# A change to a kernel

A Trainium2 kernel in raw Bass. Each change is traced through the code before it is run; then its result is given, and at the end why.

## The inputs

From the reference program:

~~~python
D_MODEL = 1024
BATCH = 1
SEQ = 2048
DEPTH = 1
HEAD_DIM = 64
N_HEADS_A = 8
N_HEADS_B = 8
WIDTH_A = N_HEADS_A * HEAD_DIM
WIDTH_B = N_HEADS_B * HEAD_DIM
MIX_WIDTH = WIDTH_A + WIDTH_B
IN_SIZES = (WIDTH_A, WIDTH_A, WIDTH_A, WIDTH_B, WIDTH_B, WIDTH_B, MIX_WIDTH)
IN_COLS = sum(IN_SIZES)
DILATED_CONFIGS = ((128, 1), (512, 4), (2048, 16))
BLK = 128
N_BUCKETS = 32
MAX_DISTANCE = 2048
LN_EPS = 1e-5
DEEPNORM_ALPHA = (2.0 * DEPTH) ** 0.25
DEEPNORM_BETA = (8.0 * DEPTH) ** -0.25
kernel_name = "hybrid_dilated_stickbreaking_deepnorm"
_drawn_inputs = setup_inputs
def setup_inputs(seed: int = 0) -> dict:
    key = jax.random.key(seed)
    ks = jax.random.split(key, 10)
    x = jax.random.normal(ks[0], (BATCH, SEQ, D_MODEL), jnp.float32)
    ln0_g = 1.0 + 0.02 * jax.random.normal(ks[1], (D_MODEL,), jnp.float32)
    ln0_b = 0.02 * jax.random.normal(ks[2], (D_MODEL,), jnp.float32)
    col_scale = np.ones((IN_COLS,), np.float32)
    offs = np.concatenate([[0], np.cumsum(IN_SIZES)])
    col_scale[offs[2]:offs[3]] = DEEPNORM_BETA
    col_scale[offs[5]:offs[6]] = DEEPNORM_BETA
    w_in = (jax.random.normal(ks[3], (DEPTH, D_MODEL, IN_COLS), jnp.float32)
            * (D_MODEL ** -0.5) * jnp.asarray(col_scale))
    w_out = (jax.random.normal(ks[4], (DEPTH, MIX_WIDTH, D_MODEL), jnp.float32)
             * (MIX_WIDTH ** -0.5) * DEEPNORM_BETA)
    b_out = 0.02 * jax.random.normal(ks[5], (DEPTH, D_MODEL), jnp.float32)
    ln_g = 1.0 + 0.02 * jax.random.normal(ks[6], (DEPTH, D_MODEL), jnp.float32)
    ln_b = 0.02 * jax.random.normal(ks[7], (DEPTH, D_MODEL), jnp.float32)
    rel_bias = 0.5 * jax.random.normal(ks[8], (N_BUCKETS, N_HEADS_A), jnp.float32)
    return {"x": x, "ln0_g": ln0_g, "ln0_b": ln0_b, "w_in": w_in, "w_out": w_out,
            "b_out": b_out, "ln_g": ln_g, "ln_b": ln_b, "rel_bias": rel_bias}
def setup_inputs(seed=0):
    import zlib
    import numpy as np
    out = dict(_drawn_inputs(seed))
    spreads = {}
    factors = {'ln0_b': 2.73, 'b_out': 3.228, 'ln_g': 2.74, 'ln_b': 2.868, 'rel_bias': 8.0}
    for name, (base, spread) in spreads.items():
        noise = np.random.default_rng([zlib.crc32(name.encode()), seed]).standard_normal(out[name].shape)
        drawn = base * np.exp(spread * noise) if base else spread * noise
        out[name] = __import__('jax').numpy.asarray(drawn.astype(out[name].dtype))
    for name, factor in factors.items():
        out[name] = (out[name] * factor).astype(out[name].dtype)
    return out
~~~

## The kernel

This version passes the check below. Parts that the changes do not touch are left out, as marked.

~~~python
from contextlib import ExitStack
import numpy as np
import concourse.bass as bass
from concourse import mybir
F32 = mybir.dt.float32
F32R = mybir.dt.float32r
ALU = mybir.AluOpType
ACT = mybir.ActivationFunctionType
T = 2048
D = 1024
DH = 64
HEADS = 8
WIDTH = HEADS * DH
IN_COLS = 6 * WIDTH + 2 * WIDTH
GATE_COL = 6 * WIDTH
P = 128
KD = D // P
TB = T // P
CH = 512
NCH = T // CH
QB = CH // P
DILATIONS = (1, 4, 16)
BAND = 128
N_BUCKETS = 32
MAX_DISTANCE = 2048
TOE = 3 * P
MASKED = -1e30
EPS = 1e-5
ALPHA = 2.0 ** 0.25
SCALE = DH ** -0.5
ROW = DH + 2
def at(it, per_turn, n):
    return it * per_turn + n
# ... lines 34 to 67 left out
class Memory:
    def __init__(self, nc, stack):
        self.nc, self.stack = nc, stack
    def sb(self, name, shape, dtype=F32):
        return self.stack.enter_context(self.nc.sbuf_tensor(name, shape, dtype))
    def ps(self, name, shape=(P, CH)):
        return self.stack.enter_context(self.nc.psum_tensor(name, list(shape), F32))
    def ring(self, name, n, shape, dtype=F32):
        return [self.sb(f"{name}{i}", shape, dtype) for i in range(n)]
    def banks(self, name, n):
        return [self.ps(f"{name}{i}") for i in range(n)]
    def sems(self, name, n):
        return [self.sem(f"{name}{i}") for i in range(n)]
    def sem(self, name):
        return self.stack.enter_context(self.nc.semaphore(name))
SEGMENTS = (("qk", 3 * WIDTH, 2 * WIDTH, 8), ("vb", 5 * WIDTH, 0, 4), ("va", 2 * WIDTH, 0, 4),
# ... lines 84 to 86 left out
def front_phase(nc, x, w_tiles, ln_g, ln_b, rel_bias, onehot, toe_d, qk_hi_d, qk_lo_d, gate_d, va_d, dv_d,
                vend_d, ident, mv, rstd, h_hi, h_lo):
    LEAD = 3
    STEPS = NCH * KD
    X_SLOTS, W_SLOTS, ST_SLOTS, ACC_SLOTS, T_SLOTS, V_SLOTS = 8, 3, 2, 4, 2, 2
    GROUPS = [(t, ch) for ch in range(NCH) for t in range(LEAD)]
    GROUPS += [(t, ch) for t in range(LEAD, W_TILES) for ch in range(NCH)]
    MAIN = LEAD * NCH
# ... lines 95 to 107 left out
    with ExitStack() as stack:
        m = Memory(nc, stack)
        x_sb = m.ring("x_sb", X_SLOTS, [P, D])
        stats = m.ring("stats", 2, [P, 12])
        neg_half = m.sb("neg_half", [P, 1])
        g_col = m.sb("g_col", [P, KD])
        b_col = m.sb("b_col", [P, KD])
        rb = m.sb("rb", [N_BUCKETS + 1, HEADS])
        w_raw = m.sb("w_raw", [P, KD, P])
        w_hi = m.ring("w_hi", W_SLOTS, [P, KD, P], F32R)
        w_lo = m.ring("w_lo", W_SLOTS, [P, KD, P], F32R)
        st = m.ring("st", ST_SLOTS, [P, 2 * CH])
        vt = m.ring("vt", 2, [P, CH + 2])
        tin = m.ring("tin", 2, [P, CH])
        vend = m.sb("vend", [P, 4, 2, TB])
        vend_t = m.sb("vend_t", [2 * TB, CH])
# ... lines 124 to 131 stand in the diff
        xh_done, tp_done = m.sem("xh_done"), m.sem("tp_done")
        full_done, hi_done, lo_done = m.sem("h_full_done"), m.sem("h_hi_done"), m.sem("h_lo_done")
        toe_mm, toe_out, toe_stored = m.sem("toe_mm"), m.sem("toe_out"), m.sem("toe_stored")
        w_loaded, w_hi_done, w_split = m.sem("w_loaded"), m.sem("w_hi_done"), m.sem("w_split")
        proj_done = m.sem("proj_done")
        first_done, second_done = m.sem("first_done"), m.sem("second_done")
        vt_done, tin_done, vtp_done = m.sem("vt_done"), m.sem("tin_done"), m.sem("vtp_done")
        vend_hi, vend_done, vend_tp, vend_copied = (m.sem("vend_hi"), m.sem("vend_done"), m.sem("vend_tp"),
                                                    m.sem("vend_copied"))
        vend_stored = m.sem("vend_stored")
        st_stored = m.sems("st_stored", ST_SLOTS)
# ... lines 143 to 148 stand in the diff
                if n >= X_SLOTS:
                    sp.wait_ge(tp_done, KD * ((n - X_SLOTS) // QB + 1))
# ... lines 151 to 159 stand in the diff
                cols = slice(ch * CH, (ch + 1) * CH)
                sp.wait_ge(second_done, n + 1)
                done = st_stored[n % ST_SLOTS]
                hi, lo = st[n % ST_SLOTS][:, 0:CH], st[n % ST_SLOTS][:, CH:2 * CH]
                if kind == "qk":
                    sp.dma_start(qk_hi_d[row:row + P, cols], hi).then_inc(done, 16)
                    sp.dma_start(qk_lo_d[row:row + P, cols], lo).then_inc(done, 16)
                elif kind == "gate":
                    sp.dma_start(gate_d[row:row + P, cols], lo).then_inc(done, 16)
                elif kind == "vb":
                    sp.dma_start(dv_d[cols, 2 * j:2 * j + 2, :].rearrange("(b p) h x -> p b (h x)", p=P),
                                 st[n % ST_SLOTS][:].rearrange("p (b y) -> p b y", b=QB)).then_inc(done, 16)
                else:
                    src = st[n % ST_SLOTS][:].rearrange("p (b h x) -> p b h x", b=QB, h=2)
                    for hh in range(2):
                        sp.dma_start(va_d[2 * j + hh, cols, :, :].rearrange("(b p) a d -> p b (a d)", p=P),
# ... lines 176 to 198 stand in the diff
                    for n in range(QB * (g + 1), QB * (g + 2)):
                        load_x(n)
                for n in range(LEAD * (g - 1), LEAD * g):
                    store(n)
            for n in range(LEAD * (NCH - 1), LEAD * NCH):
# ... lines 204 to 209 stand in the diff
                    store(n - 1)
                if n == VB_LAST + 3:
                    sp.wait_ge(vend_copied, 1)
                    for a in range(2):
                        sp.dma_start(vend_d[:, :, a, :],
                                     vend_t[a * TB:(a + 1) * TB, :].rearrange("b (h d) -> b h d", h=HEADS)) \
# ... lines 216 to 221 left out
        def _(pool):
            pool.memset(neg_half[:], -0.5).then_inc(rb_set, 1)
            pool.wait_ge(rb_set, 1)
            pool.memset(rb[:], MASKED).then_inc(rb_set, 1)
            pool.memset(ident[:], 0.0).then_inc(ident_step, 1)
            pool.wait_ge(ident_step, 1)
            pool.affine_select(out=ident[:], in_=ident[:], compare_op=ALU.not_equal, fill=1.0,
                               base=0, pattern=[[-1, P]], channel_multiplier=1) \
                .then_inc(ident_step, 1)
            for n in range(TB):
                pool.wait_ge(mv_done, n + 1)
                pool.tensor_scalar(rstd[:, n:n + 1], mv[:, n, 1:2], EPS, None, ALU.add) \
                    .then_inc(var_done, 1)
# ... lines 235 to 240 stand in the diff
                g, k = divmod(s, KD)
                if k == 0:
                    pe.wait_ge(xh_done, QB * (g + 1))
                if s >= T_SLOTS:
                    pe.wait_ge(lo_done, s - T_SLOTS + 1)
                for j in range(QB):
                    last = pe.transpose(tp[s % T_SLOTS][:, j * P:(j + 1) * P],
                                        x_sb[(QB * g + j) % X_SLOTS][:, k * P:(k + 1) * P], ident[:])
                last.then_inc(tp_done, 1)
            def products(n, k, last_of_group):
                t, ch = GROUPS[n]
                for a, (w, h) in enumerate(((w_hi, h_hi), (w_hi, h_lo), (w_lo, h_hi))):
                    last = pe.matmul(acc[n % ACC_SLOTS][:], w[w_slot(t)][:, k, :], h[ch][:, k, :],
                                     start=(k, a) == (0, 0), stop=(k, a) == (KD - 1, 2))
                if last_of_group:
                    last.then_inc(proj_done, 1)
# ... lines 257 to 263 left out
            def transpose_values(n):
                v = V_INDEX[n]
                pe.wait_ge(tin_done, v + 1)
                if v == 0:
                    pe.wait_ge(toe_out, 3)
# ... lines 269 to 277 left out
            for s in range(STEPS):
                g, k = divmod(s, KD)
                pe.wait_ge(lo_done, s + 1)
                for t in range(LEAD):
                    n = LEAD * g + t
                    if k == 0:
                        if g == 0:
                            pe.wait_ge(w_split, t + 1)
                        if n >= ACC_SLOTS:
                            wait_acc(n - ACC_SLOTS)
# ... lines 288 to 302 stand in the diff
                    pe.wait_ge(w_split, t + 1)
# ... lines 304 to 309 stand in the diff
                    pe.wait_ge(vend_done, 4 * NCH)
                    for j in range(4):
                        last = pe.transpose(tp[0][0:2 * TB, j * P:(j + 1) * P],
                                            vend[:, j, :, :].rearrange("p a b -> p (a b)"), ident[:])
                    last.then_inc(vend_tp, 1)
        @block.scalar
        def _(act):
            with nc.allow_non_contiguous_dma("two short vectors"):
                act.dma_start(g_col[:], ln_g.rearrange("(k p) -> p k", p=P)).then_inc(col_loaded, 16)
                act.dma_start(b_col[:], ln_b.rearrange("(k p) -> p k", p=P)).then_inc(col_loaded, 16)
            def high_w(t):
# ... lines 321 to 327 stand in the diff
                act.activation(tp[s % T_SLOTS][:], tp[s % T_SLOTS][:], ACT.Identity,
                               scale=g_col[:, k:k + 1], bias=b_col[:, k:k + 1]).then_inc(full_done, 1)
                act.wait_ge(full_done, s + 1)
                act.activation(h_hi[g][:, k, :], tp[s % T_SLOTS][:], ACT.Copy).then_inc(hi_done, 1)
            def first(n):
# ... lines 333 to 340 stand in the diff
                    dst = st[n % ST_SLOTS][:].bitcast(F32R).rearrange("p (q x) -> p q x", x=2 * DH)
                    src = vtp[v % V_SLOTS][:].rearrange("p (q d) -> p q d", d=DH)
                    act.activation(dst[:, :, 0:DH], src, ACT.Copy).then_inc(first_done, 1)
                    return
                act.wait_ge(proj_done, n + 1)
                hi = st[n % ST_SLOTS][:, 0:CH]
                if kind == "qk":
                    act.activation(hi.bitcast(F32R), acc[n % ACC_SLOTS][:], ACT.Copy).then_inc(first_done, 1)
                else:
                    act.activation(hi, acc[n % ACC_SLOTS][:], ACT.Sigmoid).then_inc(first_done, 1)
# ... lines 351 to 358 stand in the diff
                act.activation(vt[v % 2][:, 1:CH + 1], acc[n % ACC_SLOTS][:], ACT.Copy)
                act.activation(vt[(v + 1) % 2][:, 0:1], acc[n % ACC_SLOTS][:, CH - 1:CH], ACT.Copy) \
                    .then_inc(vt_done, 1)
            high_w(0)
            act.wait_ge(col_loaded, 32)
            for s in range(STEPS):
                g, k = divmod(s, KD)
# ... lines 366 to 376 stand in the diff
            high_w(LEAD)
            for n in range(LEAD * (NCH - 1), LEAD * NCH):
                first(n)
            for n in range(MAIN, len(GROUPS)):
# ... lines 381 to 383 left out
                if KIND[n] == "vb":
                    shifted(n)
                if n - 1 in V_INDEX:
# ... lines 387 to 392 stand in the diff
        @block.vector
        def _(dve):
            def moments(n):
                dve.wait_ge(x_loaded[n % X_SLOTS], 16 * (n // X_SLOTS + 1))
                for half in range(2):
                    last = dve.bn_stats(stats[n % 2][:, 6 * half:6 * half + 6],
# ... lines 399 to 401 left out
                dve.bn_aggr(mv[:, n, :], stats[n % 2][:]).then_inc(mv_done, 1)
            def normalise(n):
                dve.wait_ge(rstd_done, n + 1)
                dve.tensor_scalar(x_sb[n % X_SLOTS][:], x_sb[n % X_SLOTS][:], mv[:, n, 0:1],
# ... lines 406 to 412 stand in the diff
                dve.wait_ge(hi_done, s + 1)
                dve.tensor_tensor(h_lo[g][:, k, :], tp[s % T_SLOTS][:], h_hi[g][:, k, :].bitcast(F32),
                                  ALU.subtract).then_inc(lo_done, 1)
            def second(n):
                kind = KIND[n]
                dve.wait_ge(first_done, n + 1)
                if kind in ("vb", "va"):
                    v = V_INDEX[n]
                    dst = st[n % ST_SLOTS][:].rearrange("p (q x) -> p q x", x=2 * DH)
                    src = vtp[v % V_SLOTS][:].rearrange("p (q d) -> p q d", d=DH)
                    dve.tensor_tensor(dst[:, :, DH:2 * DH].bitcast(F32R), src, dst[:, :, 0:DH],
                                      ALU.subtract).then_inc(second_done, 1)
                    return
                hi, lo = st[n % ST_SLOTS][:, 0:CH], st[n % ST_SLOTS][:, CH:2 * CH]
                if kind == "qk":
                    last = dve.tensor_tensor(lo.bitcast(F32R), acc[n % ACC_SLOTS][:], hi, ALU.subtract)
                else:
                    last = dve.tensor_tensor(lo, acc[n % ACC_SLOTS][:], hi, ALU.mult)
                last.then_inc(second_done, 1)
            def out_of_acc(n):
# ... lines 433 to 440 stand in the diff
                    dve.wait_ge(proj_done, n + 1)
                    dve.tensor_copy(tin[v % 2][:], a[:]).then_inc(tin_done, 1)
                    return
# ... lines 444 to 452 left out
                else:
                    dve.tensor_tensor(tin[v % 2][:], vt[v % 2][:, 0:CH], a[:], ALU.subtract).then_inc(tin_done, 1)
                dve.wait_ge(vend_hi, v + 1)
                dve.tensor_tensor(vend[:, j, 1, ch * QB:(ch + 1) * QB].bitcast(F32R), last_rows, ends,
                                  ALU.subtract).then_inc(vend_done, 1)
# ... lines 458 to 491 left out
class HeadTiles:
    QK_LOADS = 5
    def __init__(self, nc, stack):
# ... lines 495 to 499 left out
        self.qk_loaded, self.bias_loaded = m.sems("a_qk_loaded", 2), m.sems("bias_loaded", 2)
    def qk_pieces(self, qk_hi_d, qk_lo_d, q, k, par, cols=slice(0, T)):
# ... lines 502 to 506 left out
        for dst, src in self.qk_pieces(qk_hi_d, qk_lo_d, head * DH, head * DH + WIDTH, par):
# ... lines 508 to 512 left out
def stick_phase(nc, heads, qk_hi_d, qk_lo_d, gate_d, dv_d, vend_d, toe_d, selector, mask, ident, y_d):
    TURN_HEADS = 2
    TURNS = HEADS // TURN_HEADS
    UNITS = [(par, g, c) for par in range(TURN_HEADS) for g in range(NCH) for c in range(g, -1, -1)]
    STEPS = len(UNITS) * QB
    GROUPS = TURN_HEADS * NCH
    W_SLOTS = 16
    TRANSPOSE_LAG, HIGH_LAG, LOW_LAG, VALUES_LAG = 7, 8, 8, 11
    Q_ROW, K_ROW = 2 * WIDTH, 3 * WIDTH
    with ExitStack() as stack:
# ... lines 523 to 528 left out
        W = m.ring("W", W_SLOTS, [P, CH])
# ... lines 530 to 546 left out
        av_done, low_copied, sum_done, y_done = (m.sem("b_av_done"), m.sem("o_low_copied"),
                                                 m.sem("y_sum_done"), m.sem("b_y_done"))
        QK, V, REST = HeadTiles.QK_LOADS, 2, HeadTiles.QK_LOADS + 1
        block = stack.enter_context(nc.Block())
# ... lines 551 to 586 left out
            def store(it, par, g):
                n = group_index(par, g)
                sp.wait_ge(y_done, 2 + at(it, GROUPS, n + 1))
                sp.dma_start(y_d[bass.ds(at(it, TURN_HEADS, par) * DH + WIDTH, DH), g * CH:(g + 1) * CH],
                             y_out[n % 2][:]).then_inc(y_stored[n % 2], 16)
# ... lines 592 to 613 left out
        def _(pool):
            pool.sem_inc(y_done, 2)
            pool.memset(zeros[:], 0.0).then_inc(pool_zeros_set, 1)
            pool.wait_ge(pool_zeros_set, 1)
            pool.memset(q_lo0[1][DH:P, :].bitcast(F32), 0.0).then_inc(pool_zeros_set, 1)
            pool.wait_ge(pool_zeros_set, 2)
            pool.wait_ge(sel_loaded, 16)
            pool.tensor_copy(sel[:], sel_f[:]).then_inc(sel_done, 1)
            pool.wait_ge(sel_done, 1)
            def apply_gate(it, par, g):
                n = group_index(par, g)
                if g == 0:
                    pool.wait_ge(rest_loaded[par], at(it, 16 * REST, 16 * REST))
                pool.wait_ge(sum_done, 2 + at(it, GROUPS, n + 1))
                pool.wait_ge(y_stored[n % 2], at(it, 16 * GROUPS // 2, 16 * (n // 2 + 1)))
                pool.tensor_tensor(y_out[n % 2][:], y_sum[n % 2][:], gate[par][:, g * CH:(g + 1) * CH],
                                   ALU.mult).then_inc(y_done, 1)
            def turn(it):
                for par in range(TURN_HEADS):
                    for g in range(NCH):
                        apply_gate(it, par, g)
            with pool.Fori(0, TURNS - 1) as it:
                turn(it)
            turn(TURNS - 1)
# ... lines 638 to 778 left out
def dilated_phase(nc, heads, qk_hi_d, qk_lo_d, gate_d, va_d, toe_d, ident, y_d):
    TURN_HEADS = 2
# ... lines 781 to 800 left out
    STEPS = TURN_HEADS * NB
# ... lines 802 to 811 left out
    with ExitStack() as stack:
# ... lines 813 to 841 left out
        sp_passed = m.sem("a_sp_passed")
        passed = m.sem("a_passed")
# ... lines 844 to 851 left out
        block = stack.enter_context(nc.Block())
# ... lines 853 to 1027 left out
        def _(dve):
# ... lines 1029 to 1053 left out
            def add_halves(it, par, bank, b):
                n = par * OBANKS + bank
                dve.wait_ge(low_copied, 2 + at(it, 2 * OBANKS, n + 1))
                src = o_ps[n % 2][:].rearrange("p (i a d) -> p i a d", i=4, a=2)
# ... lines 1058 to 1091 left out
            def merge_last(ch):
# ... lines 1093 to 1097 left out
                for c in range(3):
                    src = rows[1][:, 0, tiles, 0:DH] if c == 0 else moved[:, c - 1, tiles, 0:DH]
                    share = factor[:, c, tiles].unsqueeze(2).broadcast_to([P, 4, DH])
                    dve.tensor_tensor(out if c == 0 else part, src, share, ALU.mult).then_inc(last_step, 1)
# ... lines 1102 to 1135 left out
        def _(pool):
            def merge(it, par):
                h = at(it, 2, par)
                pool.wait_ge(weigh_done, h + 1)
                if par == 0:
                    pool.wait_ge(y_done, at(it, NCH, NCH))
                out = y_pos[:, :, par * DH:(par + 1) * DH]
                for c in range(3):
                    src = rows[par][:, 0, :, 0:DH] if c == 0 else moved[:, c - 1, :, 0:DH]
                    share = factor[:, c, :].unsqueeze(2).broadcast_to([P, TB, DH])
                    if c == 0:
                        pool.tensor_tensor(out, src, share, ALU.mult).then_inc(pool_step, 1)
                    else:
                        pool.tensor_tensor(term[:], src, share, ALU.mult).then_inc(pool_step, 1)
                        pool.wait_ge(pool_step, h * 4 + 2 * c)
                        last = pool.tensor_tensor(out, out, term[:], ALU.add)
                        if c == 1:
                            last.then_inc(pool_step, 1)
                            pool.wait_ge(pool_step, h * 4 + 3)
                        else:
                            last.then_inc(merged, 1)
            pool.sem_inc(merged, 1)
            with pool.Fori(0, PAIRS - 1) as it:
                merge(it, 0)
# ... lines 1160 to 1181 stand in the diff
        b_out_row = m.sb("b_out_row", [P, D])
        g_row, b_row = m.sb("g_row", [P, D]), m.sb("b_row", [P, D])
        stats = m.ring("stats4_", 2, [P, 12])
# ... lines 1185 to 1377 stand in the diff
    qk_lo_d = nc.dram_tensor("qk_lo_d", [4 * WIDTH, T], F32)
    gate_d = nc.dram_tensor("gate_d", [2 * WIDTH, T], F32)
    va_d = nc.dram_tensor("va_d", [HEADS, T, 2, DH], F32)
    dv_d = nc.dram_tensor("dv_d", [T, HEADS, 2 * DH], F32)
    vend_d = nc.dram_tensor("vend_d", [TB, HEADS, 2, DH], F32)
    y_d = nc.dram_tensor("y_d", [2 * WIDTH, T], F32)
    with ExitStack() as stack:
        ident = stack.enter_context(nc.sbuf_tensor("ident", [P, P], F32))
        mv = stack.enter_context(nc.sbuf_tensor("mv", [P, TB, 2], F32))
        rstd = stack.enter_context(nc.sbuf_tensor("rstd", [P, TB], F32))
# ... lines 1388 to 1397 left out
def lay_out(x, w_in):
    w = np.asarray(w_in)[0]
    cols = [w[:, c:c + tiles * P] for _, c, _, tiles in SEGMENTS]
    w = np.concatenate(cols, axis=1).reshape(KD, P, W_TILES, P)
    return np.ascontiguousarray(np.asarray(x)[0]), np.ascontiguousarray(w.transpose(2, 1, 0, 3))
def kernel(x, ln0_g, ln0_b, w_in, w_out, b_out, ln_g, ln_b, rel_bias):
    from concourse import bacc
    from concourse.bass_utils import run_bass_kernel_spmd
    x2, w_tiles = lay_out(x, w_in)
# ... lines 1407 to 1422 left out
~~~

## The check

Each version is built for the chip and then run in the instruction-level simulator with its race detector on. The run must end, and the outputs must be finite and agree with the reference within bounds. A version can fail by a data race, a semaphore race, a deadlock, NaN or inf, wrong values, a read of memory that it has not written, or a refusal by the build. The simulator fills memory that was never written with NaN and refuses most reads of bytes that still belong to an earlier tile.

## Change 1, to the kernel above

~~~diff
--- before.py
+++ after.py
@@ -124,8 +124,9 @@
         tp = m.banks("ln_tp", T_SLOTS)
         acc = m.banks("proj", ACC_SLOTS)
         vtp = m.banks("vtp", V_SLOTS)
+        toe_ps = (vtp[0], vtp[1], tp[0])
         x_loaded = m.sems("x_loaded", X_SLOTS)
-        col_loaded, rb_loaded, oh_loaded = m.sem("col_loaded"), m.sem("rb_loaded"), m.sem("oh_loaded")
+        col_loaded, toe_loaded = m.sem("col_loaded"), m.sem("toe_loaded")
         ident_step, rb_set = m.sem("ident_step"), m.sem("rb_set")
         stats_done, mv_done, var_done, rstd_done = (m.sem("stats_done"), m.sem("mv_done"), m.sem("var_done"),
                                                     m.sem("rstd_done"))
@@ -143,6 +144,10 @@
         block = stack.enter_context(nc.Block())
         def w_slot(t):
             return t % W_SLOTS
+        def raw_of(t):
+            if 0 < t < LEAD:
+                return x_sb[X_SLOTS - LEAD + t][:].rearrange("p (k c) -> p k c", k=KD)
+            return w_raw[:]
         @block.sync
         def _(sp):
             def load_x(n):
@@ -151,9 +156,9 @@
                 sp.dma_start(x_sb[n % X_SLOTS][:], x[n * P:(n + 1) * P, :]) \
                     .then_inc(x_loaded[n % X_SLOTS], 16)
             def load_w(t):
-                if t >= 1:
+                if t >= LEAD:
                     sp.wait_ge(w_split, t)
-                sp.dma_start(w_raw[:], w_tiles[t]).then_inc(w_loaded, 16)
+                sp.dma_start(raw_of(t), w_tiles[t]).then_inc(w_loaded, 16)
             def store(n):
                 t, ch = GROUPS[n]
                 kind, row, j = TILES[t]
@@ -176,23 +181,14 @@
                                      src[:, :, hh, :]).then_inc(done, 16)
             for n in range(4):
                 load_x(n)
-            load_w(0)
+            for t in range(LEAD):
+                load_w(t)
             load_x(4)
             load_x(5)
-            load_w(1)
+            sp.wait_ge(w_split, 2)
             load_x(6)
+            sp.wait_ge(w_split, 3)
             load_x(7)
-            load_w(2)
-            sp.wait_ge(rb_set, 2)
-            sp.dma_start(rb[0:N_BUCKETS, :], rel_bias).then_inc(rb_loaded, 16)
-            for c in range(3):
-                where = vt[c] if c < 2 else tin[0]
-                sp.dma_start(where[0:N_BUCKETS + 1, 0:TOE], onehot[:, c * TOE:(c + 1) * TOE]) \
-                    .then_inc(oh_loaded, 16)
-            for c in range(3):
-                sp.wait_ge(toe_out, c + 1)
-                src = st[c % 2][0:HEADS, (c // 2) * CH:(c // 2) * CH + TOE]
-                sp.dma_start(toe_d[c], src.unsqueeze(1).broadcast_to([HEADS, P, TOE])).then_inc(toe_stored, 16)
             load_w(LEAD)
             for g in range(1, NCH):
                 if g + 1 < NCH:
@@ -204,6 +200,13 @@
                 store(n)
             for n in range(MAIN, len(GROUPS)):
                 t, ch = GROUPS[n]
+                if n == MAIN:
+                    sp.wait_ge(rb_set, 2)
+                    sp.dma_start(rb[0:N_BUCKETS, :], rel_bias).then_inc(toe_loaded, 16)
+                    sp.wait_ge(tp_done, STEPS)
+                    for c in range(3):
+                        sp.dma_start(x_sb[c][0:N_BUCKETS + 1, 0:TOE], onehot[:, c * TOE:(c + 1) * TOE]) \
+                            .then_inc(toe_loaded, 16)
                 if ch == 1 and t + 1 < W_TILES:
                     load_w(t + 1)
                 if n > MAIN:
@@ -235,6 +238,11 @@
                 pool.wait_ge(var_done, n + 1)
                 pool.tensor_tensor(rstd[:, n:n + 1], rstd[:, n:n + 1], neg_half[:], ALU.pow) \
                     .then_inc(rstd_done, 1)
+            pool.wait_ge(toe_out, 3)
+            for c in range(3):
+                src = x_sb[3 + c][0:HEADS, 0:TOE]
+                pool.dma_start(toe_d[c], src.unsqueeze(1).broadcast_to([HEADS, P, TOE])).then_inc(toe_stored, 16)
+            pool.wait_ge(toe_stored, 16 * 3)
         @block.tensor
         def _(pe):
             def transposes(s):
@@ -288,15 +296,6 @@
                     products(n, k, k == KD - 1)
                 if s + T_SLOTS < STEPS:
                     transposes(s + T_SLOTS)
-                if s == 3:
-                    pe.wait_ge(rb_loaded, 16)
-                    pe.wait_ge(oh_loaded, 16 * 3)
-                    for c in range(3):
-                        where = vt[c] if c < 2 else tin[0]
-                        if c == 2:
-                            pe.wait_ge(toe_out, 1)
-                        pe.matmul(vtp[c % 2][0:HEADS, 0:TOE], rb[:], where[0:N_BUCKETS + 1, 0:TOE],
-                                  start=True, stop=True).then_inc(toe_mm, 1)
             for n in range(MAIN, len(GROUPS)):
                 t, ch = GROUPS[n]
                 if ch == 0:
@@ -304,6 +303,11 @@
                 wait_acc(n - ACC_SLOTS)
                 for k in range(KD):
                     products(n, k, k == KD - 1)
+                if n == MAIN + 3:
+                    pe.wait_ge(toe_loaded, 16 * 4)
+                    for c in range(3):
+                        pe.matmul(toe_ps[c][0:HEADS, 0:TOE], rb[:], x_sb[c][0:N_BUCKETS + 1, 0:TOE],
+                                  start=True, stop=True).then_inc(toe_mm, 1)
                 if n - 1 in V_INDEX:
                     transpose_values(n - 1)
                 if n == VB_LAST + 2:
@@ -321,7 +325,7 @@
                 act.wait_ge(w_loaded, 16 * (t + 1))
                 if t >= W_SLOTS:
                     act.wait_ge(proj_done, max(n for n, (u, _) in enumerate(GROUPS) if u == t - W_SLOTS) + 1)
-                act.activation(w_hi[w_slot(t)][:], w_raw[:], ACT.Copy).then_inc(w_hi_done, 1)
+                act.activation(w_hi[w_slot(t)][:], raw_of(t), ACT.Copy).then_inc(w_hi_done, 1)
             def normed(s):
                 g, k = divmod(s, KD)
                 act.wait_ge(tp_done, s + 1)
@@ -333,8 +337,6 @@
                 kind = KIND[n]
                 if n >= ST_SLOTS:
                     act.wait_ge(st_stored[n % ST_SLOTS], stored_by(n - ST_SLOTS))
-                else:
-                    act.wait_ge(toe_stored, 16 * 3)
                 if kind in ("vb", "va"):
                     v = V_INDEX[n]
                     act.wait_ge(vtp_done, v + 1)
@@ -351,8 +353,6 @@
             def shifted(n):
                 v = V_INDEX[n]
                 ch = GROUPS[n][1]
-                if v == 0:
-                    act.wait_ge(toe_mm, 3)
                 if v >= 1:
                     act.wait_ge(tin_done, v)
                 act.wait_ge(proj_done, n + 1)
@@ -366,11 +366,6 @@
                 normed(s)
                 if s in (0, 1):
                     high_w(s + 1)
-                if s in (3, 4, 5):
-                    c = s - 3
-                    act.wait_ge(toe_mm, c + 1)
-                    act.activation(st[c % 2][0:HEADS, (c // 2) * CH:(c // 2) * CH + TOE],
-                                   vtp[c % 2][0:HEADS, 0:TOE], ACT.Copy, scale=1.0 / SCALE).then_inc(toe_out, 1)
                 if g > 0 and k == 0:
                     for n in range(LEAD * (g - 1), LEAD * g):
                         first(n)
@@ -387,6 +382,11 @@
                     first(n - 1)
                 if n not in V_INDEX:
                     first(n)
+                if n == MAIN + 3:
+                    act.wait_ge(toe_mm, 3)
+                    for c in range(3):
+                        act.activation(x_sb[3 + c][0:HEADS, 0:TOE], toe_ps[c][0:HEADS, 0:TOE], ACT.Copy,
+                                       scale=1.0 / SCALE).then_inc(toe_out, 1)
                 if n == VB_LAST + 2:
                     act.wait_ge(vend_tp, 1)
                     act.activation(vend_t[:], tp[0][0:2 * TB, :], ACT.Copy).then_inc(vend_copied, 1)
@@ -406,7 +406,7 @@
                                   rstd[:, n:n + 1], ALU.subtract, ALU.mult).then_inc(xh_done, 1)
             def low_w(t):
                 dve.wait_ge(w_hi_done, t + 1)
-                dve.tensor_tensor(w_lo[w_slot(t)][:], w_raw[:], w_hi[w_slot(t)][:].bitcast(F32),
+                dve.tensor_tensor(w_lo[w_slot(t)][:], raw_of(t), w_hi[w_slot(t)][:].bitcast(F32),
                                   ALU.subtract).then_inc(w_split, 1)
             def low_h(s):
                 g, k = divmod(s, KD)
@@ -433,8 +433,6 @@
                 v = V_INDEX[n]
                 t, ch = GROUPS[n]
                 a = acc[n % ACC_SLOTS]
-                if v == 0:
-                    dve.wait_ge(toe_mm, 3)
                 if v >= 2:
                     dve.wait_ge(vtp_done, v - 1)
                 if KIND[n] == "va":
@@ -1160,22 +1158,18 @@
                 merge(it, 1)
             merge(PAIRS - 1, 0)
 def output_phase(nc, x, mv_all, rstd_all, y_d, w_out, ln0_g, ln0_b, b_out, ln_g, ln_b, out):
-    TURN_TILES = 2
-    W_SLOTS = 8
-    TURNS = TB // TURN_TILES
+    SLOTS = 4
     HALVES = D // CH
-    STEPS = TURN_TILES * HALVES
+    RAW = 4
     with ExitStack() as stack:
         m = Memory(nc, stack)
-        wo_raw = m.ring("wo_raw", W_SLOTS, [P, D])
+        wo_raw = m.ring("wo_raw", RAW, [P, D])
         wo_hi = m.sb("wo_hi", [P, KD, D], F32R)
         wo_lo = m.sb("wo_lo", [P, KD, D], F32R)
-        y_sb = m.ring("y_sb", 2, [P, KD, P])
-        y_hi = m.ring("y_hi", 2, [P, KD, P], F32R)
-        y_lo = m.ring("y_lo", 2, [P, KD, P], F32R)
-        x_sb = m.ring("x4_", 2, [P, D])
-        xh = m.ring("xh4_", 2, [P, D])
-        base = m.ring("base", 2, [P, D])
+        y_sb = m.ring("y_sb", SLOTS, [P, KD, P])
+        y_hi = m.ring("y_hi", SLOTS, [P, KD, P], F32R)
+        y_lo = m.ring("y_lo", SLOTS, [P, KD, P], F32R)
+        base = m.ring("base", SLOTS, [P, D])
         u = m.ring("u", 2, [P, D])
         res = m.ring("res", 2, [P, D])
         g_res, b_res = m.sb("g_res", [P, D]), m.sb("b_res", [P, D])
@@ -1185,193 +1179,180 @@
         mv = m.ring("mv4_", 2, [P, 2])
         rstd = m.ring("rstd4_", 2, [P, 1])
         neg_half = m.sb("neg_half4", [P, 1])
-        acc = m.banks("out_ps", STEPS)
-        wo_loaded = m.sems("wo_loaded", W_SLOTS)
-        y_loaded, x_loaded = m.sems("y4_loaded", 2), m.sems("x4_loaded", 2)
+        acc = m.banks("out_ps", SLOTS * HALVES)
+        wo_loaded = m.sems("wo_loaded", RAW)
+        y_loaded, x_loaded = m.sems("y4_loaded", SLOTS), m.sems("x4_loaded", SLOTS)
         res_rows_loaded, out_rows_loaded = m.sem("res_rows_loaded"), m.sem("out_rows_loaded")
         rows_scaled, rows_ready, neg_half_set = m.sem("rows_scaled"), m.sem("rows_ready"), m.sem("neg_half4_set")
         wo_hi_done, wo_split = m.sem("wo_hi_done"), m.sem("wo_split")
         y_hi_done, y_split = m.sem("y_hi_done"), m.sem("y_split")
-        xh_ready = m.sem("xh4_ready")
         base_step, base_done = m.sem("base_step"), m.sem("base_done")
         mm_done, sum_done, stats_done, mv_done = (m.sem("out_mm_done"), m.sem("u_done"),
                                                   m.sem("stats4_done"), m.sem("mv4_done"))
         var_done, rstd_done, norm_step, res_done = (m.sem("var4_done"), m.sem("rstd4_done"),
                                                     m.sem("norm_step"), m.sem("res_done"))
-        passed, pool_passed, sp_passed = m.sem("passed4_"), m.sem("pool_passed4_"), m.sem("sp_passed4_")
         stored = m.sems("out_stored", 2)
         block = stack.enter_context(nc.Block())
         @block.sync
         def _(sp):
-            def load_y(n, j):
-                sp.dma_start(y_sb[j][:], y_d[:, bass.ds(n * P, P)].rearrange("(k p) t -> p k t", p=P)) \
-                    .then_inc(y_loaded[j], 16)
-            def load_x(n, j):
-                sp.dma_start(x_sb[j][:], x[bass.ds(n * P, P), :]).then_inc(x_loaded[j], 16)
-            load_y(0, 0)
-            for k in range(KD):
-                if k >= W_SLOTS:
-                    sp.wait_ge(wo_split, k - W_SLOTS + 1)
-                sp.dma_start(wo_raw[k % W_SLOTS][:], w_out[k * P:(k + 1) * P, :]) \
-                    .then_inc(wo_loaded[k % W_SLOTS], 16)
-            load_y(1, 1)
+            def load_y(n):
+                if n >= SLOTS:
+                    sp.wait_ge(y_split, n - SLOTS + 1)
+                sp.dma_start(y_sb[n % SLOTS][:], y_d[:, n * P:(n + 1) * P].rearrange("(k p) t -> p k t", p=P)) \
+                    .then_inc(y_loaded[n % SLOTS], 16)
+            def load_x(n):
+                if n >= SLOTS:
+                    sp.wait_ge(sum_done, HALVES * (n - SLOTS + 1))
+                sp.dma_start(base[n % SLOTS][:], x[n * P:(n + 1) * P, :]).then_inc(x_loaded[n % SLOTS], 16)
+            def load_wo(k):
+                if k >= RAW:
+                    sp.wait_ge(wo_split, k - RAW + 1)
+                sp.dma_start(wo_raw[k % RAW][:], w_out[k * P:(k + 1) * P, :]).then_inc(wo_loaded[k % RAW], 16)
+            def store(n):
+                sp.wait_ge(res_done, n + 1)
+                sp.dma_start(out[n * P:(n + 1) * P, :], res[n % 2][:]).then_inc(stored[n % 2], 16)
+            load_y(0)
+            load_wo(0)
+            load_y(1)
+            load_wo(1)
+            load_y(2)
+            load_y(3)
+            for k in range(2, KD):
+                load_wo(k)
             for row, src in ((g_res, ln0_g), (b_res, ln0_b), (b_out_row, b_out)):
                 sp.dma_start(row[:], src.partition_broadcast(P)).then_inc(res_rows_loaded, 16)
-            load_x(0, 0)
-            load_x(1, 1)
+            for n in range(SLOTS):
+                load_x(n)
+            for n in range(SLOTS, 2 * SLOTS):
+                load_y(n)
             for row, src in ((g_row, ln_g), (b_row, ln_b)):
                 sp.dma_start(row[:], src.partition_broadcast(P)).then_inc(out_rows_loaded, 16)
-            with sp.Fori(0, TURNS - 1) as it:
-                for j in range(TURN_TILES):
-                    n = at(it, TURN_TILES, j)
-                    sp.wait_ge(y_split, n + 1)
-                    sp.sem_inc(sp_passed, 1)
-                    sp.wait_ge(xh_ready, n + 1)
-                    load_y(n + TURN_TILES, j)
-                    load_x(n + TURN_TILES, j)
+            for n in range(TB):
+                if n + SLOTS < TB:
+                    load_x(n + SLOTS)
+                if n + 2 * SLOTS < TB:
+                    load_y(n + 2 * SLOTS)
+                store(n)
+            for i in range(2):
+                sp.wait_ge(stored[i], 16 * TB // 2)
         @block.gpsimd
         def _(pool):
-            pool.sem_inc(base_done, 2)
             pool.memset(neg_half[:], -0.5).then_inc(neg_half_set, 1)
             pool.wait_ge(neg_half_set, 1)
-            pool.wait_ge(rows_ready, 1)
-            def make_base(it, j):
-                n = at(it, TURN_TILES, j)
-                pool.wait_ge(xh_ready, n + 1)
-                pool.wait_ge(sum_done, at(it, STEPS, 2 * (j + 1)))
-                pool.tensor_tensor(base[j][:], xh[j][:], g_res[:], ALU.mult).then_inc(base_step, 1)
-                pool.wait_ge(base_step, n + 1)
-                pool.tensor_tensor(base[j][:], base[j][:], b_res[:], ALU.add).then_inc(base_done, 1)
-            def make_rstd(it, j):
-                n = at(it, TURN_TILES, j)
+            for n in range(TB):
                 pool.wait_ge(mv_done, n + 1)
-                pool.sem_inc(pool_passed, 1)
-                pool.tensor_scalar(rstd[j][:], mv[j][:, 1:2], EPS, None, ALU.add).then_inc(var_done, 1)
+                pool.tensor_scalar(rstd[n % 2][:], mv[n % 2][:, 1:2], EPS, None, ALU.add).then_inc(var_done, 1)
                 pool.wait_ge(var_done, n + 1)
-                pool.tensor_tensor(rstd[j][:], rstd[j][:], neg_half[:], ALU.pow).then_inc(rstd_done, 1)
-            make_base(0, 0)
-            with pool.Fori(0, TURNS - 1) as it:
-                make_base(it, 1)
-                make_rstd(it, 0)
-                make_base(at(it, 1, 1), 0)
-                make_rstd(it, 1)
-            make_base(TURNS - 1, 1)
-            make_rstd(TURNS - 1, 0)
-            make_rstd(TURNS - 1, 1)
+                pool.tensor_tensor(rstd[n % 2][:], rstd[n % 2][:], neg_half[:], ALU.pow).then_inc(rstd_done, 1)
+        @block.tensor
+        def _(pe):
+            def products(n, k):
+                for half in range(HALVES):
+                    if k == 0 and n >= SLOTS:
+                        pe.wait_ge(sum_done, HALVES * (n - SLOTS) + half + 1)
+                    cols = slice(half * CH, (half + 1) * CH)
+                    for a, (y, w) in enumerate(((y_hi, wo_hi), (y_hi, wo_lo), (y_lo, wo_hi))):
+                        last = pe.matmul(acc[(n % SLOTS) * HALVES + half][:], y[n % SLOTS][:, k, :], w[:, k, cols],
+                                         start=(k, a) == (0, 0), stop=(k, a) == (KD - 1, 2))
+                    if k == KD - 1:
+                        last.then_inc(mm_done, 1)
+            for k in range(KD):
+                pe.wait_ge(wo_split, k + 1)
+                for n in range(SLOTS):
+                    if k == 0:
+                        pe.wait_ge(y_split, n + 1)
+                    products(n, k)
+            for n in range(SLOTS, TB):
+                pe.wait_ge(y_split, n + 1)
+                for k in range(KD):
+                    products(n, k)
         @block.scalar
         def _(act):
             def high_wo(k):
-                act.wait_ge(wo_loaded[k % W_SLOTS], 16 * (k // W_SLOTS + 1))
-                act.activation(wo_hi[:, k, :], wo_raw[k % W_SLOTS][:], ACT.Copy).then_inc(wo_hi_done, 1)
-            def high_y(it, j):
-                n = at(it, TURN_TILES, j)
-                act.wait_ge(y_loaded[j], at(it, 16, 16))
-                act.wait_ge(sum_done, at(it, STEPS, 2 * (j + 1)))
-                act.activation(y_hi[j][:], y_sb[j][:], ACT.Copy).then_inc(y_hi_done, 1)
-            act.sem_inc(stored[0], 16)
-            act.sem_inc(stored[1], 16)
-            high_y(0, 0)
-            for k in range(KD):
+                act.wait_ge(wo_loaded[k % RAW], 16 * (k // RAW + 1))
+                act.activation(wo_hi[:, k, :], wo_raw[k % RAW][:], ACT.Copy).then_inc(wo_hi_done, 1)
+            def high_y(n):
+                act.wait_ge(y_loaded[n % SLOTS], 16 * (n // SLOTS + 1))
+                if n >= SLOTS:
+                    act.wait_ge(mm_done, HALVES * (n - SLOTS + 1))
+                act.activation(y_hi[n % SLOTS][:], y_sb[n % SLOTS][:], ACT.Copy).then_inc(y_hi_done, 1)
+            high_y(0)
+            high_wo(0)
+            high_y(1)
+            high_wo(1)
+            high_y(2)
+            high_y(3)
+            for k in range(2, KD):
                 high_wo(k)
-            high_y(0, 1)
             act.wait_ge(res_rows_loaded, 16 * 3)
             for row in (g_res, b_res):
                 act.activation(row[:], row[:], ACT.Copy, scale=ALPHA).then_inc(rows_scaled, 1)
-            def store(it, j):
-                n = at(it, TURN_TILES, j)
-                act.wait_ge(res_done, n + 1)
-                act.dma_start(out[bass.ds(n * P, P), :], res[j][:]).then_inc(stored[j], 16)
-            with act.Fori(0, TURNS - 1) as it:
-                for j in range(TURN_TILES):
-                    high_y(at(it, 1, 1), j)
-                    store(it, j)
-            for j in range(TURN_TILES):
-                store(TURNS - 1, j)
-            for j in range(TURN_TILES):
-                act.wait_ge(stored[j], 16 + 16 * TURNS)
-        @block.tensor
-        def _(pe):
-            def products(it, j, first):
-                n = at(it, TURN_TILES, j)
-                pe.wait_ge(y_split, n + 1)
-                for half in range(HALVES):
-                    s = j * HALVES + half
-                    pe.wait_ge(sum_done, at(it, STEPS, s + 1))
-                    cols = slice(half * CH, (half + 1) * CH)
-                    for k in range(KD):
-                        if first and half == 0:
-                            pe.wait_ge(wo_split, k + 1)
-                        for a, (y, w) in enumerate(((y_hi, wo_hi), (y_hi, wo_lo), (y_lo, wo_hi))):
-                            last = pe.matmul(acc[s][:], y[j][:, k, :], w[:, k, cols],
-                                             start=(k, a) == (0, 0), stop=(k, a) == (KD - 1, 2))
-                    last.then_inc(mm_done, 1)
-            for j in range(TURN_TILES):
-                products(0, j, j == 0)
-            with pe.Fori(1, TURNS) as it:
-                for j in range(TURN_TILES):
-                    products(it, j, False)
+            for n in range(SLOTS, TB):
+                high_y(n)
         @block.vector
         def _(dve):
-            dve.sem_inc(sum_done, STEPS)
-            def split_y(it, j):
-                n = at(it, TURN_TILES, j)
+            def split_y(n):
                 dve.wait_ge(y_hi_done, n + 1)
-                dve.tensor_tensor(y_lo[j][:], y_sb[j][:], y_hi[j][:].bitcast(F32), ALU.subtract) \
-                    .then_inc(y_split, 1)
-            def normalise_x(it, j):
-                n = at(it, TURN_TILES, j)
-                dve.wait_ge(x_loaded[j], at(it, 16, 16))
+                dve.tensor_tensor(y_lo[n % SLOTS][:], y_sb[n % SLOTS][:], y_hi[n % SLOTS][:].bitcast(F32),
+                                  ALU.subtract).then_inc(y_split, 1)
+            def split_wo(k):
+                dve.wait_ge(wo_hi_done, k + 1)
+                dve.tensor_tensor(wo_lo[:, k, :], wo_raw[k % RAW][:], wo_hi[:, k, :].bitcast(F32),
+                                  ALU.subtract).then_inc(wo_split, 1)
+            def make_base(n):
+                b = base[n % SLOTS]
+                dve.wait_ge(x_loaded[n % SLOTS], 16 * (n // SLOTS + 1))
+                dve.scalar_tensor_tensor(b[:], b[:], mv_all[:, n, 0:1], g_res[:], ALU.subtract, ALU.mult) \
+                    .then_inc(base_step, 1)
+                dve.wait_ge(base_step, n + 1)
+                dve.scalar_tensor_tensor(b[:], b[:], rstd_all[:, n:n + 1], b_res[:], ALU.mult, ALU.add) \
+                    .then_inc(base_done, 1)
+            def add_base(n):
                 dve.wait_ge(base_done, n + 1)
-                dve.tensor_scalar(xh[j][:], x_sb[j][:], mv_all[:, bass.ds(n, 1), 0:1].rearrange("p o a -> p (o a)"),
-                                  rstd_all[:, bass.ds(n, 1)], ALU.subtract, ALU.mult).then_inc(xh_ready, 1)
-            def add_base(it, j):
-                n = at(it, TURN_TILES, j)
-                dve.wait_ge(base_done, 2 + n + 1)
                 for half in range(HALVES):
-                    s = j * HALVES + half
                     cols = slice(half * CH, (half + 1) * CH)
-                    dve.wait_ge(mm_done, at(it, STEPS, s + 1))
-                    dve.tensor_tensor(u[j][:, cols], acc[s][:], base[j][:, cols], ALU.add) \
-                        .then_inc(sum_done, 1)
-                dve.wait_ge(sum_done, STEPS + at(it, STEPS, 2 * (j + 1)))
+                    dve.wait_ge(mm_done, HALVES * n + half + 1)
+                    dve.tensor_tensor(u[n % 2][:, cols], acc[(n % SLOTS) * HALVES + half][:],
+                                      base[n % SLOTS][:, cols], ALU.add).then_inc(sum_done, 1)
                 for half in range(HALVES):
-                    last = dve.bn_stats(stats[j][:, 6 * half:6 * half + 6], u[j][:, half * CH:(half + 1) * CH])
+                    dve.wait_ge(sum_done, HALVES * n + half + 1)
+                    last = dve.bn_stats(stats[n % 2][:, 6 * half:6 * half + 6],
+                                        u[n % 2][:, half * CH:(half + 1) * CH])
                 last.then_inc(stats_done, 1)
                 dve.wait_ge(stats_done, n + 1)
-                dve.sem_inc(passed, 1)
-                dve.bn_aggr(mv[j][:], stats[j][:]).then_inc(mv_done, 1)
-            def normalise(it, j):
-                n = at(it, TURN_TILES, j)
+                dve.bn_aggr(mv[n % 2][:], stats[n % 2][:]).then_inc(mv_done, 1)
+            def normalise(n):
+                r = res[n % 2]
                 dve.wait_ge(rstd_done, n + 1)
-                dve.wait_ge(out_rows_loaded, 16 * 2)
-                dve.tensor_scalar(u[j][:], u[j][:], mv[j][:, 0:1], rstd[j][:], ALU.subtract, ALU.mult) \
+                if n == 0:
+                    dve.wait_ge(out_rows_loaded, 16 * 2)
+                if n >= 2:
+                    dve.wait_ge(stored[n % 2], 16 * (n // 2))
+                dve.scalar_tensor_tensor(r[:], u[n % 2][:], mv[n % 2][:, 0:1], g_row[:], ALU.subtract, ALU.mult) \
                     .then_inc(norm_step, 1)
-                dve.wait_ge(norm_step, at(it, 2 * TURN_TILES, 2 * j + 1))
-                dve.wait_ge(stored[j], at(it, 16, 16))
-                dve.tensor_tensor(res[j][:], u[j][:], g_row[:], ALU.mult).then_inc(norm_step, 1)
-                dve.wait_ge(norm_step, at(it, 2 * TURN_TILES, 2 * j + 2))
-                dve.tensor_tensor(res[j][:], res[j][:], b_row[:], ALU.add).then_inc(res_done, 1)
-            def split_wo(k):
-                dve.wait_ge(wo_hi_done, k + 1)
-                dve.tensor_tensor(wo_lo[:, k, :], wo_raw[k % W_SLOTS][:], wo_hi[:, k, :].bitcast(F32),
-                                  ALU.subtract).then_inc(wo_split, 1)
-            split_y(0, 0)
-            for k in range(KD):
+                dve.wait_ge(norm_step, n + 1)
+                dve.scalar_tensor_tensor(r[:], r[:], rstd[n % 2][:], b_row[:], ALU.mult, ALU.add) \
+                    .then_inc(res_done, 1)
+            split_y(0)
+            split_wo(0)
+            split_y(1)
+            split_wo(1)
+            split_y(2)
+            split_y(3)
+            for k in range(2, KD):
                 split_wo(k)
-            split_y(0, 1)
-            normalise_x(0, 0)
             dve.wait_ge(rows_scaled, 2)
             dve.tensor_tensor(b_res[:], b_res[:], b_out_row[:], ALU.add).then_inc(rows_ready, 1)
-            normalise_x(0, 1)
-            with dve.Fori(0, TURNS - 1) as it:
-                for j in range(TURN_TILES):
-                    add_base(it, j)
-                    normalise_x(at(it, 1, 1), j)
-                    split_y(at(it, 1, 1), j)
-                    normalise(it, j)
-            for j in range(TURN_TILES):
-                add_base(TURNS - 1, j)
-                normalise(TURNS - 1, j)
+            dve.wait_ge(rows_ready, 1)
+            make_base(0)
+            make_base(1)
+            for n in range(TB):
+                add_base(n)
+                if n + 2 < TB:
+                    make_base(n + 2)
+                if n + SLOTS < TB:
+                    split_y(n + SLOTS)
+                normalise(n)
 def build(nc, x, ln0_g, ln0_b, w_tiles, w_out, b_out, ln_g, ln_b, rel_bias, onehot, selector, mask, out):
     toe_d = nc.dram_tensor("toe_d", [3, HEADS, P, TOE], F32)
     qk_hi_d = nc.dram_tensor("qk_hi_d", [4 * WIDTH, T], F32)
~~~

### Trace

1. The diff in order.
 - Front setup: new `toe_ps = (vtp[0], vtp[1], tp[0])`; `rb_loaded`/`oh_loaded` merged into `toe_loaded`.
 - `raw_of(t)`: weight tiles 1 and 2 go to `x_sb` slots, the others to `w_raw`. `load_w` waits on `w_split` only for t >= 3.
 - SP start: three `load_w` in a row, two `w_split` waits before `load_x(6)`/`load_x(7)`; the Toeplitz loads and stores are removed.
 - SP at n == MAIN: `rb` and one-hot loads, the latter into `x_sb[0..2]`.
 - Pool: stores of `toe_d` from `x_sb[3..5]`. PE and ACT: Toeplitz work moves to n == MAIN + 3. Waits on `toe_stored` and `toe_mm` go from `first`, `shifted` and `out_of_acc`.
 - `high_w`/`low_w` read `raw_of(t)`.
 - `output_phase`: loops unrolled, SLOTS = 4, RAW = 4, eight banks, base computed in place on DVE, stores from SP.

2. Raw weight slots. X_SLOTS - LEAD + t is 6 for t = 1 and 7 for t = 2. A slot is [P, 1024], viewed as [P, 8, 128], so the shape fits. `load_x(6)` follows `sp.wait_ge(w_split, 2)` and `load_x(7)` follows `w_split >= 3`. `w_split` counts DVE's `low_w`, each of which waits for `w_hi_done`, so both readers have finished before x overwrites the slot. `load_w(3)` waits for `w_split >= 3`, after tile 0 has left `w_raw`. The memory reuse is ordered.

3. Completion of those loads. Can the wait in `high_w(0)` be met by the wrong transfer? Before, `load_w(t)` for t >= 1 waited `w_split >= t`, so at most one weight DMA was in flight on `w_loaded`.
 Now `for t in range(LEAD): load_w(t)` issues tiles 0, 1 and 2 with no wait between them, each with `.then_inc(w_loaded, 16)`. The readers wait `act.wait_ge(w_loaded, 16 * (t + 1))`: 16, 32, 48.
 The Trainium skill's DMA page says that a transfer's 16 increments come from engines that finish independently, that two DMAs in flight on one semaphore can fill each other's count, and that completion is not FIFO per issuing engine.
 Value 16 can therefore be, for example, 10 increments of tile 0 and 6 of tile 1. `high_w(0)` would then read `w_raw` rows not yet landed. `high_w(1)` at 32 has the same ambiguity with tile 2 in flight. Only 48 names a complete state.
 Does anything else order them? ACT's only further wait before `high_w(0)` in the printed lines is none: `high_w(0)` comes before `act.wait_ge(col_loaded, 32)`. `w_split` comes after the read. The wait at 16 can be met by different increments; this stays open as a fault.

4. Do other semaphores share the shape? `x_loaded` is one per slot. `toe_loaded` takes four DMAs but its only printed wait is `16 * 4`, the full total. `toe_stored` is waited at 48, its total. `col_loaded` is waited at 32, its total. These close; `w_loaded` alone has partial waits with several transfers in flight.

5. Start-up deadlock? `load_x(7)` now needs `low_w(2)`, which needs `high_w(2)` after `normed(1)`. `normed(1)` needs only x tiles 0 to 3. If DVE's main loop placed `moments(7)` before `low_w(2)` it would block, but that loop is left out, so nothing is claimed.

6. Toeplitz buffers. MAIN is 12 and MAIN + 3 = 15, which is t = 3, ch = 3, kind qk. SP waits `tp_done >= STEPS` (32) before writing `x_sb[0..2]`, so every transpose has read them. PE waits `toe_loaded >= 64`, then writes `vtp[0]`, `vtp[1]`, `tp[0]`. `tp[0]` was last read by `low_h(30)`, and PE passed `lo_done >= 32` at s = 31. The first value transposes come with t = 8 (n = 32 on), behind `pe.wait_ge(toe_out, 3)`.
 ACT writes `x_sb[3..5]` after `toe_mm >= 3`; PE's matmuls follow its transposes, and MATMULs complete in program order. Pool DMAs after `toe_out >= 3` and waits for 48. `rb` rows 0 to 31 come by DMA after `rb_set >= 2`, and row 32 is the memset. Nothing open. PE at 15 waits for SP's n = 12 block, which waits only on earlier PE work, so there is no cycle.

7. Removed waits. `first` no longer needs `toe_stored`, since `st` holds no Toeplitz rows; `shifted` and `out_of_acc` no longer need `toe_mm`, since `vt` and `tin` hold no one-hot data.

8. Output space. Old rings: 32 + 64 + 24 + 24 (x, xh, base) + 16 + 20 = 180 KiB. New: 16 + 64 + 48 + 16 + 16 + 20 = 180 KiB. Equal. PSUM: 4 × 2 = 8 banks of [P, 512], exactly eight.

9. Output SP order. `load_wo(4)` waits `wo_split >= 1`; DVE does `split_y(0)`, `split_wo(0)` first, fed by ACT's `high_y(0)`, `high_wo(0)`. `load_y(4..7)` wait for `y_split` 1 to 4. In the loop, n = 0: `load_x(4)` needs `sum_done >= 2`, `load_y(8)` needs `y_split >= 5`, which DVE gives at n = 0 before `normalise(0)`; `store(0)` follows. Middle n = 6: `load_x(10)` needs 14, given by `add_base(6)`. Last stores: 8 per `stored` semaphore, 128 = `16 * TB // 2`. It drains.

10. Output PE. Tiles 0 to 3 interleave over k in eight separate banks, so each `start` clears only its own. Tile 4 waits `sum_done >= 1` and `>= 2` for its halves. `high_y(4)` waits `mm_done >= 2`, and `mm_done` increments run tile by tile at k = 7. Correct.

11. Output DVE. `base` becomes (x - mean) * ALPHA g, then * rstd + (ALPHA b + b_out), the same algebra. `base_step` separates the two in-place steps. `load_x(n)` into `base` waits for both sums of n - 4. `u`, `mv` and `stats` of slot n % 2 are released by `norm_step` and `rstd_done`. `rstd[n % 2]` is read by the second step of `normalise(n - 2)`, and Pool overwrites it after `mv_done` n + 1, raised by a later DVE instruction; the PSUM page calls the VectorE queue strict FIFO. `res` waits for `stored`. Nothing worse than step 3.

12. Weighing. The only fault established by printed lines is step 3: three weight DMAs in flight on `w_loaded`, with waits at 16 and 32 that mixed increments can satisfy. It stands at the start of the first phase, before any Toeplitz or output change runs, and holds on every build since no wait separates the loads. Its data consequence is a possible early read of `w_raw`, but the semaphore is what is ambiguous first. The unseen DVE order in step 5 is a lesser doubt. The forecast is a semaphore race on `w_loaded`.

Verdict before the run: it fails with a semaphore race (chance of passing: 14 in 100).

### Result

The version failed with a semaphore race.

~~~text
SemaphoreRace: Activation (I-4196) waits for semaphore $124 w_loaded >= 16, which can be met by SP (I-56) (incremented it to 16) and also by SP (I-58) (incremented it to 48): on hardware the wait may pass after either.
~~~

## Trying a fix

Step 3 found it. The Activation wait w_loaded >= 16 is high_w(0)'s; SP I-56, reaching 16, is load_w(0), and SP I-58, reaching 48, is load_w(2). Tiles in flight together and awaited one by one need separate semaphores, which leaves the overlapped loads intact. Other printed rings already have them.

~~~diff
--- before.py
+++ after.py
@@ -134,5 +134,5 @@
         full_done, hi_done, lo_done = m.sem("h_full_done"), m.sem("h_hi_done"), m.sem("h_lo_done")
         toe_mm, toe_out, toe_stored = m.sem("toe_mm"), m.sem("toe_out"), m.sem("toe_stored")
-        w_loaded, w_hi_done, w_split = m.sem("w_loaded"), m.sem("w_hi_done"), m.sem("w_split")
+        w_loaded, w_hi_done, w_split = m.sems("w_loaded", LEAD), m.sem("w_hi_done"), m.sem("w_split")
         proj_done = m.sem("proj_done")
         first_done, second_done = m.sem("first_done"), m.sem("second_done")
@@ -159,5 +159,5 @@
                 if t >= LEAD:
                     sp.wait_ge(w_split, t)
-                sp.dma_start(raw_of(t), w_tiles[t]).then_inc(w_loaded, 16)
+                sp.dma_start(raw_of(t), w_tiles[t]).then_inc(w_loaded[t % LEAD], 16)
             def store(n):
                 t, ch = GROUPS[n]
@@ -323,5 +323,5 @@
                 act.dma_start(b_col[:], ln_b.rearrange("(k p) -> p k", p=P)).then_inc(col_loaded, 16)
             def high_w(t):
-                act.wait_ge(w_loaded, 16 * (t + 1))
+                act.wait_ge(w_loaded[t % LEAD], 16 * (t // LEAD + 1))
                 if t >= W_SLOTS:
                     act.wait_ge(proj_done, max(n for n, (u, _) in enumerate(GROUPS) if u == t - W_SLOTS) + 1)
~~~

Tiles 0, 1 and 2 each raise their own semaphore to 16. Tile 3 returns to the first only after w_split >= 3, and each later load also follows the split of every earlier tile, so no count is mixed. Two semaphores are added and no SBUF. The left-out DVE order could still hide a start-up deadlock, and a left-out use of w_loaded would break; both seem unlikely. Chance of passing: 84 in 100.

The patched version passed the check.

The run confirms that the race is gone, that the left-out DVE order causes no start-up deadlock and that no left-out line breaks on the indexed `w_loaded`; the patched version was not run on a chip. The patch cures the fault: a wait at 16 can be met by one load alone. No wait on other work is added, so tiles 0 to 2 still load in flight together. It costs two semaphores. The printed code shows no other place to mend.

## Why change 1 failed

The rule comes from the skill's DMA page: two DMAs in flight sharing a semaphore can fill each other's count, so each in-flight slot needs its own. Before the change, `if t >= 1: sp.wait_ge(w_split, t)` kept load t back until the earlier tile had been read and split, so only one load was in flight.

A run on a chip could read stale data: the page reports partitions read stale on trn2 in one test program with this pattern.

The trace in hindsight. The forecast was right, and step 3 decided it.

Step 6 is false in "which waits only on earlier PE work". SP's n = 12 block also waits `sp.wait_ge(rb_set, 2)`, which Pool raises with its first memsets. There is still no cycle.

Step 5 left the DVE start-up order open because that loop is not printed. The patched version keeps the same load order and ends, which settles that doubt for the simulator. Step 6's `vtp`, `rb` and `x_sb` moves pass there too.

To carry over. When a change removes the wait that kept DMAs on one semaphore apart, check every wait below their combined total. Where an increment that such a wait does not count is ordered neither after the wait nor after the increments it counts, give the loads separate semaphores. Loads that are only awaited at their combined total, like those on `toe_loaded`, can share one.
